# Strassen-style projection pairs: product order, weight-block loads and raw-ring depth reworked after a slot deadlock

A Trainium2 kernel in Tile, reviewed for correctness before it was run.

## The reference

~~~python
import jax, jax.numpy as jnp
from jax import lax
import numpy as np
D_MODEL = 2048
BATCH = 1
SEQ = 512
DEPTH = 1
CHUNK = 64
N_PREV = 8
N_BAND = N_PREV + 1
MEM_LEN = 256
HEAD_DIM = 128
W_A = 512
CONV_WIDTH = 3
H_B = 8
W_B = H_B * HEAD_DIM
H_M = 4
W_M = H_M * HEAD_DIM
N_BRANCH = 3
MAX_REL = 256
EPS = 1e-6
SPLIT_SIZES = (W_A, W_A, W_A, W_A,
               W_B, W_B, W_B, W_B,
               W_M, W_M,
               D_MODEL, D_MODEL, D_MODEL)
N_IN = sum(SPLIT_SIZES)
kernel_name = "hybrid_gated_conv_chunkattn_memory"
def rms_norm(x, g):
    xf = x.astype(jnp.float32)
    y = xf * lax.rsqrt(jnp.mean(xf * xf, axis=-1, keepdims=True) + EPS)
    return (y * g.astype(jnp.float32)).astype(x.dtype)
def short_conv_mixer(b, c, xin, conv_w):
    u = c * xin
    s = u.shape[1]
    up = jnp.pad(u, ((0, 0), (CONV_WIDTH - 1, 0), (0, 0)))
    y = up[:, 0:s] * conv_w[0]
    for tap in range(1, CONV_WIDTH):
        y = y + up[:, tap:tap + s] * conv_w[tap]
    return b * y
def relative_bias(rel_table):
    j = jnp.arange(N_BAND, dtype=jnp.int32)[:, None, None]
    iq = jnp.arange(CHUNK, dtype=jnp.int32)[None, :, None]
    ik = jnp.arange(CHUNK, dtype=jnp.int32)[None, None, :]
    rel = (N_PREV - j) * CHUNK + iq - ik
    idx = jnp.clip(rel, -MAX_REL, MAX_REL) + MAX_REL
    bias = rel_table[idx]
    return jnp.transpose(bias, (3, 1, 0, 2))[:, None]
def chunk_band_attention(q, k, v, q_g, k_g, rel_table):
    bsz, s, h, dh = q.shape
    nc = s // CHUNK
    q = rms_norm(q, q_g) * (dh ** -0.5)
    k = rms_norm(k, k_g)
    qc = q.reshape(bsz, nc, CHUNK, h, dh)
    pad = ((0, 0), (N_PREV, 0), (0, 0), (0, 0), (0, 0))
    kp = jnp.pad(k.reshape(bsz, nc, CHUNK, h, dh), pad)
    vp = jnp.pad(v.reshape(bsz, nc, CHUNK, h, dh), pad)
    scores = jnp.stack([jnp.einsum('bnqhd,bnkhd->bhnqk', qc, kp[:, j:j + nc])
                        for j in range(N_BAND)], axis=4).astype(jnp.float32)
    scores = scores + relative_bias(rel_table).astype(jnp.float32)
    valid = (jnp.arange(nc)[:, None] - N_PREV + jnp.arange(N_BAND)[None, :]) >= 0
    scores = jnp.where(valid.reshape(1, 1, nc, 1, N_BAND, 1), scores, -1e30)
    p = jax.nn.softmax(scores.reshape(bsz, h, nc, CHUNK, N_BAND * CHUNK), axis=-1)
    p = p.reshape(bsz, h, nc, CHUNK, N_BAND, CHUNK).astype(v.dtype)
    out = jnp.einsum('bhnqk,bnkhd->bnqhd', p[:, :, :, :, 0], vp[:, 0:nc])
    for j in range(1, N_BAND):
        out = out + jnp.einsum('bhnqk,bnkhd->bnqhd', p[:, :, :, :, j], vp[:, j:j + nc])
    return out.reshape(bsz, s, h * dh)
def memory_attention(q, mk, mv, q_g, k_g):
    bsz, s, h, dh = q.shape
    q = rms_norm(q, q_g) * (dh ** -0.5)
    mk = rms_norm(mk, k_g)
    sc = jnp.einsum('bshd,bmhd->bhsm', q, mk).astype(jnp.float32)
    p = jax.nn.softmax(sc, axis=-1).astype(mv.dtype)
    return jnp.einsum('bhsm,bmhd->bshd', p, mv).reshape(bsz, s, h * dh)
def setup_inputs(seed: int = 0) -> dict:
    key = jax.random.key(seed)
    ks = jax.random.split(key, 20)
    f32 = jnp.float32
    nrm = lambda k, shape, scale: jax.random.normal(k, shape, f32) * scale
    return {
        "x": nrm(ks[0], (BATCH, SEQ, D_MODEL), 1.0),
        "mem": nrm(ks[1], (BATCH, MEM_LEN, D_MODEL), 1.0),
        "norm_g": 1.0 + nrm(ks[2], (DEPTH, D_MODEL), 0.02),
        "w_in": nrm(ks[3], (DEPTH, D_MODEL, N_IN), D_MODEL ** -0.5),
        "b_gate": nrm(ks[4], (DEPTH, N_BRANCH, D_MODEL), 0.02),
        "conv_w": nrm(ks[5], (DEPTH, CONV_WIDTH, W_A), CONV_WIDTH ** -0.5),
        "q_norm_g": 1.0 + nrm(ks[6], (DEPTH, HEAD_DIM), 0.02),
        "k_norm_g": 1.0 + nrm(ks[7], (DEPTH, HEAD_DIM), 0.02),
        "rel_table": nrm(ks[8], (DEPTH, 2 * MAX_REL + 1, H_B), 0.5),
        "mem_norm_g": 1.0 + nrm(ks[9], (DEPTH, D_MODEL), 0.02),
        "w_mem_kv": nrm(ks[10], (DEPTH, D_MODEL, 2 * W_M), D_MODEL ** -0.5),
        "mq_norm_g": 1.0 + nrm(ks[11], (DEPTH, HEAD_DIM), 0.02),
        "mk_norm_g": 1.0 + nrm(ks[12], (DEPTH, HEAD_DIM), 0.02),
        "w_branch_a": nrm(ks[13], (DEPTH, W_A, D_MODEL), W_A ** -0.5),
        "w_branch_b": nrm(ks[14], (DEPTH, W_B, D_MODEL), W_B ** -0.5),
        "w_branch_m": nrm(ks[15], (DEPTH, W_M, D_MODEL), W_M ** -0.5),
        "w_out": nrm(ks[16], (DEPTH, D_MODEL, D_MODEL), (2.0 * DEPTH * D_MODEL) ** -0.5),
    }
def reference(x, mem, norm_g, w_in, b_gate, conv_w, q_norm_g, k_norm_g, rel_table,
              mem_norm_g, w_mem_kv, mq_norm_g, mk_norm_g, w_branch_a, w_branch_b,
              w_branch_m, w_out):
    bsz, s, _ = x.shape
    offsets = np.cumsum(SPLIT_SIZES)[:-1].tolist()
    for l in range(DEPTH):
        h = rms_norm(x, norm_g[l])
        proj = h @ w_in[l]
        (a_b, a_c, a_x, a_z, q, k, v, b_z, mq, m_z,
         g_a, g_b, g_m) = jnp.split(proj, offsets, axis=-1)
        ya = short_conv_mixer(a_b, a_c, a_x, conv_w[l]) * jax.nn.silu(a_z)
        ya = ya @ w_branch_a[l]
        yb = chunk_band_attention(q.reshape(bsz, s, H_B, HEAD_DIM),
                                  k.reshape(bsz, s, H_B, HEAD_DIM),
                                  v.reshape(bsz, s, H_B, HEAD_DIM),
                                  q_norm_g[l], k_norm_g[l], rel_table[l])
        yb = (yb * jax.nn.silu(b_z)) @ w_branch_b[l]
        mkv = rms_norm(mem, mem_norm_g[l]) @ w_mem_kv[l]
        mk, mv = jnp.split(mkv, 2, axis=-1)
        ym = memory_attention(mq.reshape(bsz, s, H_M, HEAD_DIM),
                              mk.reshape(bsz, MEM_LEN, H_M, HEAD_DIM),
                              mv.reshape(bsz, MEM_LEN, H_M, HEAD_DIM),
                              mq_norm_g[l], mk_norm_g[l])
        ym = (ym * jax.nn.silu(m_z)) @ w_branch_m[l]
        merged = (jax.nn.sigmoid(g_a + b_gate[l, 0]) * ya
                  + jax.nn.sigmoid(g_b + b_gate[l, 1]) * yb
                  + jax.nn.sigmoid(g_m + b_gate[l, 2]) * ym)
        x = x + merged @ w_out[l]
    return x
_drawn_inputs = setup_inputs
def setup_inputs(seed=0):
    import zlib
    import numpy as np
    out = dict(_drawn_inputs(seed))
    spreads = {}
    factors = {'norm_g': 5.846,
     'b_gate': 8.0,
     'q_norm_g': 64.0,
     'k_norm_g': 64.0,
     'rel_table': 35.968,
     'mem_norm_g': 64.0,
     'mq_norm_g': 64.0,
     'mk_norm_g': 64.0}
    for name, (base, spread) in spreads.items():
        noise = np.random.default_rng([zlib.crc32(name.encode()), seed]).standard_normal(out[name].shape)
        drawn = base * np.exp(spread * noise) if base else spread * noise
        out[name] = __import__('jax').numpy.asarray(drawn.astype(out[name].dtype))
    for name, factor in factors.items():
        out[name] = (out[name] * factor).astype(out[name].dtype)
    return out
~~~

## The kernel before

This version deadlocked:

~~~text
DeadlockException: Deadlock detected!
Tile raw_q_222_656 (needed by I-657, InstDMACopy from kernel.py::38) is waiting for a slot of tag 'raw' of pool 'ring' (bufs=10); all of that tag's slots are held by raw_q_110_464, raw_q_111_499, raw_q_112_510, raw_q_113_520, raw_q_120_497, raw_q_121_508, raw_q_122_518, raw_q_123_532, raw_q_220_606, raw_q_221_631.
If the tiles on a line above must be live at the same time, raise bufs= for their tag or give some of them another tag.
  line 740, in kernel: with tile.TileContext(nc) as tc:
~~~

~~~python
import heapq
from contextlib import ExitStack
import numpy as np
import concourse.bass as bass
import concourse.tile as tile
from concourse import mybir
from concourse.masks import make_identity
from concourse._compat import with_exitstack
F32 = mybir.dt.float32
F32R = mybir.dt.float32r
AF = mybir.ActivationFunctionType
ALU = mybir.AluOpType
AX = mybir.AxisListType
PSUM = bass.MemoryType.PSUM
P = 128
D = 2048
S = 512
MEM = 256
NK = D // P
NT = S // P
NMT = MEM // P
DH = 128
HB = 8
HM = 4
KB = 2
EPS = 1e-6
NEG = -1.0e30
ZLEN = 639
A_B, A_C, A_X, A_Z = 0, 512, 1024, 1536
C_Q, C_K, C_V, C_BZ = 2048, 3072, 4096, 5120
C_MQ, C_MZ = 6144, 6656
G_A, G_B, G_M = 7168, 9216, 11264
class Engine:
    def __init__(self, tc, engine):
        self.tc, self.engine, self.last = tc, engine, None
    def __getattr__(self, op):
        def call(*args, **kwargs):
            ins = getattr(self.engine, op)(*args, **kwargs)
            if self.last is not None:
                dep = mybir.DependencyInfo(mybir.DependencyClass.NoSync, mybir.DependencyReason.DATA)
                self.tc.add_manual_dep(ins.ins, self.last, dep, reason="in order")
            self.last = ins.ins.name
            return ins
        return call
class Step:
    def __init__(self, mm, split=None):
        self.mm, self.split = mm, split
        self.loads, self.adds, self.post = [], [], []
@with_exitstack
def trunk_layer(ctx: ExitStack, tc, x, mem, gx, gm, w_in, w_kv, bg, cw, hg, relz, w_a, w_b, w_m, w_o, out):
    nc = tc.nc
    PE, ACT, DVE = Engine(tc, nc.tensor), Engine(tc, nc.scalar), Engine(tc, nc.vector)
    POOL, SP = Engine(tc, nc.gpsimd), Engine(tc, nc.sync)
    cst = ctx.enter_context(tc.tile_pool(name="cst", bufs=1))
    big = ctx.enter_context(tc.tile_pool(name="big", bufs=1))
    ring = ctx.enter_context(tc.tile_pool(name="ring", bufs=10))
    wst = ctx.enter_context(tc.tile_pool(name="wst", bufs=3))
    cel = ctx.enter_context(tc.tile_pool(name="cel", bufs=10))
    hds = ctx.enter_context(tc.tile_pool(name="hds", bufs=1))
    sml = ctx.enter_context(tc.tile_pool(name="sml", bufs=3))
    psp = ctx.enter_context(tc.tile_pool(name="psp", bufs=8, space=PSUM))
    dram = ctx.enter_context(tc.tile_pool(name="dram", bufs=1, space=bass.MemoryType.DRAM))
    ident = cst.tile([P, P], F32, name="ident")
    make_identity(nc, ident)
    mhalf = cst.tile([P, 8], F32, name="mhalf")
    DVE.memset(mhalf, -0.5)
    gm_sb = cst.tile([P, NK], F32, name="gm_sb")
    gx_sb = cst.tile([P, NK], F32, name="gx_sb")
    cw_sb = cst.tile([P, 3, 4], F32, name="cw_sb")
    hg_sb = cst.tile([P, 4], F32, name="hg_sb")
    qg = cst.tile([P, 4], F32, name="qg")
    junk = cst.tile([P, S], mybir.dt.bfloat16, name="junk")
    rm = [cst.tile([P, 1], F32, name=f"rm{t}") for t in range(NMT)]
    def slot(i, name, shape=(P, 4, S), dtype=F32):
        return big.tile(list(shape), dtype, tag=f"s{i}", name=name)
    def cell(name, shape=(P, S)):
        return cel.tile(list(shape), F32, tag="c", name=name)
    def wide(name, shape=(P, 2, S)):
        return hds.tile(list(shape), F32, tag="pp", name=name, bufs=2)
    def raw_tile(name, shape=(P, KB, S)):
        return ring.tile(list(shape), F32, tag="raw", name=name)
    def bank(name, shape=(P, S)):
        return psp.tile(list(shape), F32, tag="ps", name=name)
    steps, later, todo, at = [], [], [], {}
    clock, seq, budget = [0], [0], [0.0]
    LOAD, SPLIT, TASK = 6, 2, 1.35
    def after(n, fn):
        seq[0] += 1
        heapq.heappush(later, (clock[0] + n, seq[0], fn))
    def at_step(i, fn):
        at.setdefault(i, []).append(fn)
    def task(cost, fn):
        todo.append((cost, fn))
    def run_steps():
        for i in range(-LOAD, len(steps)):
            clock[0] = i
            if i + LOAD < len(steps):
                for fn in steps[i + LOAD].loads:
                    fn()
            if i >= 0:
                for fn in steps[i].adds:
                    fn()
            if 0 <= i + SPLIT < len(steps) and steps[i + SPLIT].split:
                steps[i + SPLIT].split()
            if i >= 0:
                steps[i].mm()
                for fn in steps[i].post:
                    fn()
            for fn in at.pop(i, []):
                fn()
            while later and later[0][0] <= i:
                heapq.heappop(later)[2]()
            budget[0] = min(budget[0] + TASK, TASK)
            while todo and budget[0] > 0:
                cost, fn = todo.pop(0)
                budget[0] -= cost
                fn()
        flush()
    def flush():
        while later or todo:
            if later:
                clock[0] = max(clock[0], later[0][0])
                heapq.heappop(later)[2]()
            else:
                todo.pop(0)[1]()
    def rstd_of(ss, n, scale, name, r=None):
        v = sml.tile([P, n], F32, tag="rv", name=f"v_{name}")
        DVE.tensor_scalar(v, ss, scale, EPS, ALU.mult, ALU.add)
        if r is None:
            r = sml.tile([P, n], F32, tag="rr", name=f"r_{name}")
        POOL.tensor_tensor(r, v, mhalf[:, :n], op=ALU.pow)
        t = sml.tile([P, n], F32, tag="rt", name=f"t_{name}")
        DVE.tensor_mul(t, r, r)
        DVE.tensor_mul(t, t, v)
        DVE.tensor_scalar(t, t, -0.5, 1.5, ALU.mult, ALU.add)
        DVE.tensor_mul(r, r, t)
        return r
    def squares(xt, name):
        ss4 = sml.tile([P, 4], F32, tag="ss4", name=f"ss4_{name}")
        for j in range(4):
            ACT.activation(junk, xt[:, j, :], AF.Square, accum_out=ss4[:, j:j + 1])
        return ss4
    def row_rstd(ss4, name, r=None):
        ss = sml.tile([P, 1], F32, tag="ss", name=f"ss_{name}")
        DVE.tensor_reduce(ss, ss4, axis=AX.X, op=ALU.add)
        return rstd_of(ss, 1, 1.0 / D, name, r)
    def split(hi, lo, f):
        ACT.copy(hi, f)
        DVE.tensor_tensor(lo, f, hi.bitcast(F32), op=ALU.subtract)
    def split_w(raw, name):
        hi = wst.tile([P, KB, S], F32R, tag="whi", name=f"whi_{name}")
        lo = wst.tile([P, KB, S], F32R, tag="wlo", name=f"wlo_{name}")
        split(hi, lo, raw)
        return hi, lo
    def load(src, name):
        raw = raw_tile(f"raw_{name}")
        SP.dma_start(raw, src.rearrange("(k p) n -> p k n", p=P))
        return raw
    def products(banks, w, acts, first, last, cont=False):
        whi, wlo = w
        for kk in range(KB):
            for t, ps in enumerate(banks):
                hi, lo = acts(kk, t)
                for i, (l, r) in enumerate(((hi, whi), (hi, wlo), (lo, whi))):
                    PE.matmul(ps, l, r[:, kk, :], start=first and kk == 0 and i == 0,
                              stop=last and kk == KB - 1 and i == 2, skip_group_check=cont)
    def slab(name, src, nk, act, nt, done):
        state = {}
        n = nk // KB
        for c in range(n):
            def do_load(c=c):
                state["raw", c] = load(src[c * KB * P:(c + 1) * KB * P, :], f"{name}_{c}")
            def do_split(c=c):
                state["w", c] = split_w(state["raw", c], f"{name}_{c}")
            def mm(c=c):
                if c == 0:
                    state["ps"] = [bank(f"ps_{name}_{t}") for t in range(nt)]
                products(state["ps"], state["w", c], lambda kk, t: act(c * KB + kk, t), c == 0, c == n - 1)
            st = Step(mm, do_split)
            st.loads.append(do_load)
            if c == n - 1:
                st.post.append(lambda: [done(t, state["ps"][t]) for t in range(nt)])
            steps.append(st)
    ORDER = ("P1", "P5", "P6", "P3", "P7", "P2", "P4")
    LEFT = {"P1": "A11", "P5": "S1", "P6": "S2", "P3": "S4", "P7": "S3", "P2": "A12", "P4": "A22"}
    def pair(name, left, w, done, bias=None, pool=()):
        n = NK // 2 // KB
        s0 = len(steps)
        raw, ps, cs, st8 = {}, {}, {}, {}
        def loader(b, kh, nh, c):
            def fn():
                raw[b, c] = load(w(kh, nh, c), f"{name}_{b}{c}")
            return fn
        def sub(what, dst, a, b, c):
            eng = POOL if what in pool else DVE
            return lambda: eng.tensor_tensor(raw[dst, c], raw[a, c], raw[b, c], op=ALU.subtract)
        source = {"P1": "11", "P5": "11", "P6": "11", "P3": "22", "P7": "12", "P2": "21", "P4": "21"}
        key = {"P1": "X", "P5": "Z", "P6": "Y", "P3": "Z", "P7": "Y", "P2": "V", "P4": "Y"}
        def bias_of(i):
            return st8["bias"][i]
        def evac(p):
            b = ps[key[p]]
            new = lambda what: [cell(f"{what}_{name}{t}") for t in range(2)]
            if p == "P1":
                if bias is None:
                    cs["a"] = cs["b"] = new("pa")
                    for t in range(2):
                        ACT.copy(cs["a"][t], b[t])
                else:
                    cs["a"], cs["b"] = new("pa"), new("pb")
                    for t in range(2):
                        DVE.tensor_tensor(cs["a"][t], b[t], bias_of(0), op=ALU.add)
                        DVE.tensor_tensor(cs["b"][t], b[t], bias_of(1), op=ALU.add)
            if p == "P5":
                cs["f"] = new("pf")
                for t in range(2):
                    DVE.tensor_tensor(cs["f"][t], b[t], cs["b"][t], op=ALU.add)
            if p == "P6":
                cs["e"] = new("pe") if bias is None else cs["b"]
                for t in range(2):
                    DVE.tensor_tensor(cs["e"][t], b[t], cs["b"][t], op=ALU.add)
            if p == "P3":
                for t in range(2):
                    DVE.tensor_tensor(cs["e"][t], b[t], cs["e"][t], op=ALU.add)
                done(1, 0, cs["e"])
            if p == "P7":
                for t in range(2):
                    DVE.tensor_tensor(cs["f"][t], b[t], cs["f"][t], op=ALU.add)
                done(1, 2, cs["f"])
            if p == "P2":
                cs["g"] = new("pg")
                for t in range(2):
                    DVE.tensor_tensor(cs["g"][t], b[t], cs["a"][t], op=ALU.add)
                done(0, 0, cs["g"])
            if p == "P4":
                for t in range(2):
                    DVE.tensor_tensor(cs["a"][t], b[t], cs["a"][t], op=ALU.add)
                done(0, 2, cs["a"])
        for p in ORDER:
            for c in range(n):
                def do_split(p=p, c=c):
                    st8["w", p, c] = split_w(raw[source[p], c], f"{name}_{p}_{c}")
                def mm(p=p, c=c):
                    k = key[p]
                    if k not in ps:
                        ps[k] = [bank(f"ps{k}_{name}_{t}") for t in range(2)]
                    hi, lo = left(LEFT[p])
                    opens = p in ("P1", "P5", "P2", "P6")
                    def acts(kk, t):
                        kt, ts = c * KB + kk, slice(t * P, (t + 1) * P)
                        return hi[:, kt, ts], lo[:, kt, ts]
                    products(ps[k], st8["w", p, c], acts, opens and c == 0, c == n - 1, not opens)
                st = Step(mm, do_split)
                if c == n - 1:
                    st.post.append(lambda p=p: evac(p))
                steps.append(st)
        for c in range(n):
            steps[s0 + c].loads.append(loader("11", 0, 0, c))
            steps[s0 + 1 + c].loads.append(loader("12", 0, 1, c))
            steps[s0 + 7 + c].loads.append(loader("22", 1, 1, c))
            steps[s0 + 19 + c].loads.append(loader("21", 1, 0, c))
            steps[s0 + c].adds.append(sub("T1", "11", "12", "11", c))
            steps[s0 + 5 + c].adds.append(sub("T2", "11", "22", "11", c))
            steps[s0 + (10, 12, 14, 16)[c] - (2 if "T3" in pool else 0)].adds.append(sub("T3", "12", "22", "12", c))
            steps[s0 + (20, 21, 22, 24)[c] - (1 if "T4" in pool else 0)].adds.append(sub("T4", "21", "21", "11", c))
        if bias is not None:
            def load_bias():
                st8["bias"] = bias()
            at_step(s0 - 2, load_bias)
    S_OF = {"A11": (0, 1), "S1": (2, 3), "S2": (4, 5), "S4": (6, 7), "S3": (8, 9), "A12": (10, 11), "A22": (12, 13)}
    def piece(dst, src, t, j):
        SP.dma_start(dst[:, j, :], src[t * P:(t + 1) * P, j * S:(j + 1) * S])
    SP.dma_start(gm_sb, gm)
    mraw = [slot(8 + t, f"mem{t}") for t in range(NMT)]
    xraw = [slot((13, 12, 3, 2)[t], f"x{t}") for t in range(NT)]
    mT = []
    def first_loads(j):
        for t in range(NMT):
            piece(mraw[t], mem, t, j)
    first_loads(0)
    def mem_piece(t, k4):
        if not mT:
            for i in range(2):
                mT.append(slot(4 + i, f"mT{i}", (P, 8, MEM)))
        pt = bank(f"pt_mem{t}_{k4}", (P, 4, P))
        for j in range(4):
            PE.transpose(pt[:, j, :], mraw[t][:, k4, j * P:(j + 1) * P], ident)
        j = (k4 % 2) * 4
        DVE.tensor_tensor(mT[k4 // 2][:, j:j + 4, t * P:(t + 1) * P], pt,
                          gm_sb[:, 4 * k4:4 * k4 + 4].unsqueeze(2).broadcast_to([P, 4, P]), op=ALU.mult)
    def mem_rstd(t):
        row_rstd(squares(mraw[t], f"mem{t}"), f"mem{t}", rm[t])
    def heads_out(name, cells, t0, gcol, dst):
        st = {}
        n = len(cells)
        def sq(i, h2):
            if "ss" not in st:
                st["ss"] = sml.tile([P, 8], F32, tag="ss8", name=f"ss_{name}{t0}")
            for h in (2 * h2, 2 * h2 + 1):
                ACT.activation(junk[:, :DH], cells[i][:, h * DH:(h + 1) * DH], AF.Square,
                               accum_out=st["ss"][:, 4 * i + h:4 * i + h + 1])
        def rstd():
            st["r"] = rstd_of(st["ss"][:, :4 * n], 4 * n, 1.0 / DH, f"{name}{t0}")
        def scale(i):
            for h in range(4):
                hs = cells[i][:, h * DH:(h + 1) * DH]
                ACT.mul(hs, hs, st["r"][:, 4 * i + h:4 * i + h + 1])
        def turn(i):
            pt = bank(f"pq_{name}{t0 + i}", (P, 4, P))
            for h in range(4):
                PE.transpose(pt[:, h, :], cells[i][:, h * DH:(h + 1) * DH], ident)
            qt = cell(f"qt_{name}{t0 + i}", (P, 4, P))
            ACT.mul(qt, pt, gcol)
            after(2, lambda: SP.dma_start(dst(t0 + i), qt))
        for i in range(n):
            task(0.9, lambda i=i: sq(i, 0))
            task(0.9, lambda i=i: sq(i, 1))
        task(2.7, rstd)
        for i in range(n):
            task(1.1, lambda i=i: scale(i))
        for i in range(n):
            task(1.0, lambda i=i: turn(i))
    mk_d = dram.tile([P, HM, MEM], F32, name="mk_d")
    v_d = dram.tile([P, HB + HM, NT, DH], F32, name="v_d")
    mk_c = []
    def kv_steps():
        st = {"ps": {}}
        for c in range(NK // KB):
            for half in range(2):
                def do_load(c=c, half=half):
                    st["raw", c, half] = load(w_kv[c * KB * P:(c + 1) * KB * P, half * S:(half + 1) * S], f"kv{half}_{c}")
                def mm(c=c, half=half):
                    if c == 0:
                        st["ps"][half] = [bank(f"ps_kv{half}_{t}") for t in range(NMT)]
                    for k in range(c * KB, (c + 1) * KB):
                        for t, ps in enumerate(st["ps"][half]):
                            PE.matmul(ps, mT[k // 8][:, k % 8, t * P:(t + 1) * P], st["raw", c, half][:, k % KB, :],
                                      start=k == 0, stop=k == NK - 1)
                s = Step(mm)
                s.loads.append(do_load)
                if c == NK // KB - 1:
                    def post(half=half):
                        cells = []
                        for t in range(NMT):
                            kv = cell(f"kv{half}_{t}")
                            ACT.mul(kv, st["ps"][half][t], rm[t])
                            cells.append(kv)
                            if half:
                                after(2, lambda t=t, kv=kv: SP.dma_start(v_d[:, HB:, t, :], kv.rearrange("p (h d) -> p h d", d=DH)))
                        if not half:
                            heads_out("mk", cells, 0, hg_sb[:, 3:4], lambda t: mk_d[:, :, t * P:(t + 1) * P])
                    s.post.append(post)
                steps.append(s)
    kv_steps()
    for j in range(1, 4):
        steps[j - 1].loads.append(lambda j=j: first_loads(j))
    steps[2].loads.append(lambda: [SP.dma_start(d, s) for d, s in ((gx_sb, gx), (hg_sb, hg), (cw_sb, cw))])
    for i in range(16):
        steps[3 + i // 2].loads.append(lambda i=i: piece(xraw[i // 4], x, i // 4, i % 4))
    for k4 in range(4):
        at_step((-3, 0, 3, 5)[k4], lambda k4=k4: [mem_piece(t, k4) for t in range(NMT)])
    for t in range(NMT):
        at_step(9 + t, lambda t=t: mem_rstd(t))
    at_step(5, lambda: DVE.tensor_scalar_mul(qg, hg_sb, float(DH) ** -0.5))
    class Blocks:
        def __init__(self, pre, slots, place):
            self.pre, self.slots, self.place, self.at, self.part = pre, slots, place, {}, {}
        def f(self, key, i):
            if key == (1, 1):
                if key not in self.part:
                    self.part[key] = [wide(f"{self.pre}f_11{j}", (P, 4, MEM)) for j in range(2)]
                return self.part[key][i]
            if key not in self.part:
                name = self.pre + "f_" + "".join(map(str, key))
                self.part[key] = slot(self.place[key], name, (P, 8, MEM))
            return self.part[key][:, 4 * i:4 * i + 4, :]
        def split(self, b, i, key):
            if b not in self.at:
                self.at[b] = [slot(n, f"{self.pre}{b}_{w}", (P, 8, MEM), F32R)
                              for n, w in zip(self.slots[b], ("hi", "lo"))]
            rows = slice(4 * i, 4 * i + 4)
            split(self.at[b][0][:, rows, :], self.at[b][1][:, rows, :], self.f(key, i))
        def combine(self, d, a, b, op, i):
            DVE.tensor_tensor(self.f(d, i), self.f(a, i), self.f(b, i), op=op)
        def do(self, what, i):
            if what == "s1":
                self.combine("S12", (0, 1), (1, 1), ALU.add, i)
            elif what == "s2":
                self.combine("S12", "S12", (0, 0), ALU.subtract, i)
            elif what == "s4":
                self.combine("S4", (1, 0), "S12", ALU.subtract, i)
            elif what == "s3":
                self.combine((0, 1), (0, 0), (0, 1), ALU.subtract, i)
            else:
                key = {"A11": (0, 0), "S1": "S12", "S2": "S12", "S4": "S4", "S3": (0, 1), "A12": (1, 0), "A22": (1, 1)}
                self.split(what, i, key[what])
        def left(self, b):
            return self.at[b]
    H = Blocks("h", S_OF, {(0, 0): 7, (0, 1): 13, (1, 0): 6, "S12": 12, "S4": 13})
    def x_norm(t):
        r = row_rstd(squares(xraw[t], f"x{t}"), f"x{t}")
        for j in range(4):
            if j % 2:
                ACT.mul(xraw[t][:, j, :], xraw[t][:, j, :], r)
            else:
                DVE.tensor_scalar_mul(xraw[t][:, j, :], xraw[t][:, j, :], r)
    def x_turn(t, k4):
        pt = bank(f"pt_x{t}_{k4}", (P, 4, P))
        for j in range(4):
            PE.transpose(pt[:, j, :], xraw[t][:, k4, j * P:(j + 1) * P], ident)
        DVE.tensor_tensor(H.f((k4 // 2, t // 2), k4 % 2)[:, :, (t % 2) * P:(t % 2 + 1) * P], pt,
                          gx_sb[:, 4 * k4:4 * k4 + 4].unsqueeze(2).broadcast_to([P, 4, P]), op=ALU.mult)
    for t in range(NT):
        b = 2 + 2 * t
        at_step(b, lambda t=t: x_norm(t))
        at_step(b + 1, lambda t=t: [x_turn(t, 0), x_turn(t, 1)])
        at_step(b + 2, lambda t=t: [x_turn(t, 2), x_turn(t, 3)])
    for i in range(2):
        for n, what in ((6 + i, "A11"), (8 + i, "A12"), (11, "s1"), (12, "s3"), (13, "S3"), (14, "S1"), (15, "s2"),
                        (16, "s4"), (17 + i, "S4"), (19 + i, "S2"), (22 + i, "A22")):
            at_step(n, lambda i=i, what=what: H.do(what, i))
    def w_pair(src, c0, c1=None):
        cols = (c0, c0 + S if c1 is None else c1)
        def w(kh, nh, c):
            r = (kh * NK // 2 + c * KB) * P
            return src[r:r + KB * P, cols[nh]:cols[nh] + S]
        return w
    qk_d = dram.tile([P, HB, 2, S], F32, name="qk_d")
    mq_d = dram.tile([P, HM, S], F32, name="mq_d")
    z_d = dram.tile([P, HB + HM, NT, DH], F32, name="z_d")
    yo_d = dram.tile([P, HB + HM, NT, DH], F32, name="yo_d")
    y_d = dram.tile([P, 4, S], F32, name="y_d")
    wt_d = dram.tile([P, 4, S], F32, name="wt_d")
    g_d = [dram.tile([P, NT, D], F32, name=f"g_d{b}") for b in "abm"]
    def spill(dst, cells, t0, n=2):
        for i, c in enumerate(cells):
            after(n, lambda i=i, c=c: SP.dma_start(dst(t0 + i), by_head(c)))
    def of_heads(d, h0, t):
        return d[:, h0:h0 + 4, t, :]
    def by_head(c):
        return c.rearrange("p (h d) -> p h d", d=DH)
    def qk_done(name, gcol, i):
        def done(half, t0, cells):
            heads_out(f"{name}{half}", cells, t0, gcol, lambda t: qk_d[:, 4 * half:4 * half + 4, i, t * P:(t + 1) * P])
        return done
    def silu(c, name):
        sg = cell(f"sg_{name}")
        ACT.activation(sg, c, AF.Sigmoid)
        DVE.tensor_mul(c, c, sg)
    def v_done(half, t0, cells):
        spill(lambda t: of_heads(v_d, 4 * half, t), cells, t0)
    def silu_out(cells, t0, dst, name):
        for i, c in enumerate(cells):
            task(0.7, lambda i=i, c=c: [silu(c, name), after(2, lambda: SP.dma_start(dst(t0 + i), by_head(c)))])
    def bz_done(half, t0, cells):
        silu_out(cells, t0, lambda t: of_heads(z_d, 4 * half, t), "bz")
    def mqz_done(half, t0, cells):
        if half:
            silu_out(cells, t0, lambda t: of_heads(z_d, HB, t), "mz")
        else:
            heads_out("mq", cells, t0, qg[:, 2:3], lambda t: mq_d[:, :, t * P:(t + 1) * P])
    pair("q", H.left, w_pair(w_in, C_Q), qk_done("q", qg[:, 0:1], 0))
    pair("k", H.left, w_pair(w_in, C_K), qk_done("k", hg_sb[:, 1:2], 1))
    pair("v", H.left, w_pair(w_in, C_V), v_done)
    kept, uT = {}, []
    def turned(c, name, put):
        pt = bank(f"pt_{name}", (P, 4, P))
        for j in range(4):
            PE.transpose(pt[:, j, :], c[:, j * P:(j + 1) * P], ident)
        put(pt)
    def conv():
        for j in range(4):
            u = uT[j // 2][:, j % 2, :]
            y = cell(f"cv{j}")
            ACT.mul(y, u, cw_sb[:, 2, j:j + 1])
            DVE.scalar_tensor_tensor(y[:, 1:], u[:, :S - 1], cw_sb[:, 1, j:j + 1], y[:, 1:], ALU.mult, ALU.add)
            DVE.scalar_tensor_tensor(y[:, 2:], u[:, :S - 2], cw_sb[:, 0, j:j + 1], y[:, 2:], ALU.mult, ALU.add)
            after(3, lambda j=j, y=y: SP.dma_start(y_d[:, j, :], y))
    def u_turn(t, c):
        if not uT:
            uT.extend(wide(f"uT{i}") for i in range(2))
        def put(pt):
            for i in range(2):
                ACT.copy(uT[i][:, :, t * P:(t + 1) * P], pt[:, 2 * i:2 * i + 2, :])
        turned(c, f"u{t}", put)
        if t == NT - 1:
            task(1.5, conv)
    def cx_done(half, t0, cells):
        for i, c in enumerate(cells):
            t = t0 + i
            if half:
                kept["x", t] = c
            else:
                def go(t=t, c=c):
                    DVE.tensor_mul(c, c, kept["x", t])
                    task(0.8, lambda: u_turn(t, c))
                task(0.1, go)
    def w_turn(t, c):
        def put(pt):
            wt = cell(f"wt{t}", (P, 4, P))
            ACT.copy(wt, pt)
            after(2, lambda: SP.dma_start(wt_d[:, :, t * P:(t + 1) * P], wt))
        turned(c, f"w{t}", put)
    def bz_conv_done(half, t0, cells):
        for i, c in enumerate(cells):
            t = t0 + i
            if half:
                kept["z", t] = c
                task(0.7, lambda c=c: silu(c, "az"))
            else:
                def go(t=t, c=c):
                    DVE.tensor_mul(c, c, kept["z", t])
                    task(0.8, lambda: w_turn(t, c))
                task(0.1, go)
    pair("cx", H.left, w_pair(w_in, A_C, A_X), cx_done)
    pair("bz", H.left, w_pair(w_in, C_BZ), bz_done)
    pair("mqz", H.left, w_pair(w_in, C_MQ), mqz_done)
    pair("az", H.left, w_pair(w_in, A_B, A_Z), bz_conv_done)
    n_g = len(steps)
    def gate_pair(br, i, gc):
        bi = "abm".index(br)
        def bias():
            b = [cell(f"bg_{br}{i}_{j}") for j in range(2)]
            for j in range(2):
                c0 = (2 * i + j) * S
                SP.dma_start(b[j], bg[bi:bi + 1, c0:c0 + S].broadcast_to([P, S]))
            return b
        def done(half, t0, cells):
            for k, c in enumerate(cells):
                after(1, lambda k=k, c=c: SP.dma_start(
                    g_d[bi][:, t0 + k, (2 * i + half) * S:(2 * i + half + 1) * S], c))
        pair(f"g{br}{i}", H.left, w_pair(w_in, gc + 2 * S * i), done, bias, ("T3", "T4"))
    for br, gc in (("a", G_A), ("b", G_B), ("m", G_M)):
        for i in range(2):
            gate_pair(br, i, gc)
    n_h = len(steps)
    units = [(h, t) for h in range(HB + HM) for t in range(NT)]
    EVERY, LAG_T, LAG_V = 3, 2, 4
    hd = {}
    live = {}
    def take_qk(h):
        qk = hds.tile([P, 2, S], F32, tag="qk", name=f"qk{h}")
        if h < HB:
            SP.dma_start(qk, qk_d[:, h, :, :])
            bias = hds.tile([P, S], F32, tag="bias", name=f"bias{h}")
            skew = dram.tile([P, ZLEN], F32, tag="skew", name=f"skew{h}", bufs=2)
            SP.dma_start(skew, relz[h:h + 1, :].broadcast_to([P, ZLEN]))
            SP.dma_start(bias, bass.AP(tensor=skew.tensor, offset=skew.offset + 127, ap=[[ZLEN - 1, P], [1, S]]))
            DVE.memset(bias[0:64, S - 64:], NEG)
            hd["bias", h] = bias
        else:
            SP.dma_start(qk[:, 0, :], mq_d[:, h - HB, :])
            SP.dma_start(qk[:, 1, :MEM], mk_d[:, h - HB, :])
        hd["qk", h] = qk
    def take_v(h):
        n = NT if h < HB else NMT
        v = hds.tile([P, NT, DH], F32, tag="v", name=f"v{h}")
        z = hds.tile([P, NT, DH], F32, tag="z", name=f"z{h}", bufs=2)
        SP.dma_start(v[:, :n, :], v_d[:, h, :n, :])
        SP.dma_start(z, z_d[:, h, :, :])
        hd["v", h], hd["z", h] = v, z
    def scores(u):
        h, t = units[u]
        n = (t + 1) * P if h < HB else MEM
        qk = hd["qk", h]
        ps = bank(f"psc{u}")
        PE.matmul(ps[:, :n], qk[:, 0, t * P:(t + 1) * P], qk[:, 1, :n], start=True, stop=True)
        pp = wide(f"p{u}")
        p = pp[:, 0, :n]
        nm = sml.tile([P, 1], F32, tag="nm", name=f"nm{u}")
        rs = sml.tile([P, 1], F32, tag="rs", name=f"rs{u}")
        if h < HB:
            DVE.tensor_tensor_reduce(p, ps[:, :n], hd["bias", h][:, S - n:], -1.0, 3.0e38, ALU.add, ALU.min, nm)
            ACT.activation(p, p, AF.Exp, bias=nm, scale=-1.0, accum_out=rs)
        else:
            DVE.tensor_reduce(nm, ps[:, :n], axis=AX.X, op=ALU.max, negate=True)
            ACT.activation(p, ps[:, :n], AF.Exp, bias=nm, accum_out=rs)
        live[u] = (pp, rs, n)
        if t == NT - 1 and h + 1 < HB + HM:
            take_qk(h + 1)
    def turn(u):
        pp, rs, n = live[u]
        pt = bank(f"ptp{u}")
        for kt in range(n // P):
            PE.transpose(pt[:, kt * P:(kt + 1) * P], pp[:, 0, kt * P:(kt + 1) * P], ident)
        DVE.reciprocal(rs, rs)
        ACT.copy(pp[:, 1, :n], pt[:, :n])
    def values(u):
        h, t = units[u]
        pp, rs, n = live.pop(u)
        v, z = hd["v", h], hd["z", h]
        po = bank(f"po{u}", (P, DH))
        for kt in range(n // P):
            PE.matmul(po, pp[:, 1, kt * P:(kt + 1) * P], v[:, kt, :], start=(kt == 0), stop=(kt == n // P - 1))
        DVE.scalar_tensor_tensor(z[:, t, :], po, rs, z[:, t, :], ALU.mult, ALU.mult)
        if t == NT - 1:
            after(1, lambda: SP.dma_start(yo_d[:, h, :, :], z))
            if h + 1 < HB + HM:
                take_v(h + 1)
    at_step(n_g - 3, lambda: [take_qk(0), take_v(0)])
    for u in range(len(units)):
        i = n_g + EVERY * u
        at_step(i, lambda u=u: scores(u))
        at_step(i + LAG_T, lambda u=u: turn(u))
        at_step(i + LAG_V, lambda u=u: values(u))
    ysp, yin = {}, {}
    def y_in(name, h0, a):
        yin[name] = slot(a, f"{name}_in", (P, 4, NT, DH))
        SP.dma_start(yin[name], yo_d[:, h0:h0 + 4, :, :])
    def y_turn(name, t, a, b):
        if name not in ysp:
            ysp[name] = (slot(a, f"{name}_hi", dtype=F32R), slot(b, f"{name}_lo", dtype=F32R))
        pt = bank(f"pt_{name}{t}", (P, 4, P))
        for j in range(4):
            PE.transpose(pt[:, j, :], yin[name][:, j, t, :], ident)
        ts = slice(t * P, (t + 1) * P)
        hi, lo = ysp[name][0][:, :, ts], ysp[name][1][:, :, ts]
        ACT.copy(hi, pt)
        DVE.tensor_tensor(lo, pt, hi.bitcast(F32), op=ALU.subtract)
    for name, h0, s_in, n, a, b in (("yb0", 0, 0, -20, 2, 3), ("yb1", 4, 1, -16, 4, 5), ("ym", HB, 0, -12, 6, 7)):
        at_step(n_h + (n - 4 if name != "ym" else n - 1), lambda name=name, h0=h0, s_in=s_in: y_in(name, h0, s_in))
        for t in range(NT):
            at_step(n_h + n + t, lambda name=name, t=t, a=a, b=b: y_turn(name, t, a, b))
    yc = {}
    def ya_in():
        yc["y"], yc["w"] = slot(1, "yT"), slot(0, "wT")
        SP.dma_start(yc["y"], y_d[:, :, :])
        SP.dma_start(yc["w"], wt_d[:, :, :])
        ysp["ya"] = (slot(8, "ya_hi", dtype=F32R), slot(9, "ya_lo", dtype=F32R))
    def ya_of(i):
        a = yc["y"][:, 2 * i:2 * i + 2, :]
        DVE.tensor_mul(a, a, yc["w"][:, 2 * i:2 * i + 2, :])
        split(ysp["ya"][0][:, 2 * i:2 * i + 2, :], ysp["ya"][1][:, 2 * i:2 * i + 2, :], a)
    at_step(n_h - 8, ya_in)
    for i in range(2):
        at_step(n_h - 4 + i, lambda i=i: ya_of(i))
    def act_y(names):
        def act(k, t):
            hi, lo = ysp[names[k // 4]]
            ts = slice(t * P, (t + 1) * P)
            return hi[:, k % 4, ts], lo[:, k % 4, ts]
        return act
    mg = {}
    M_SLOT = (10, 11, 12, 13)
    def branch(br, n, src, nk, names, first, end):
        bi = "abm".index(br)
        ns = slice(n * S, (n + 1) * S)
        g = {}
        s0 = len(steps)
        def get_g():
            for t in range(NT):
                g[t] = cell(f"g_{br}{n}_{t}")
                SP.dma_start(g[t], g_d[bi][:, t, ns])
        def sigmoid():
            for t in range(NT):
                ACT.activation(g[t], g[t], AF.Sigmoid)
        def done(t, ps):
            if first:
                if t == 0:
                    mg[n] = slot(M_SLOT[n], f"mg{n}")
                DVE.tensor_tensor(mg[n][:, t, :], ps, g[t], op=ALU.mult)
                return
            DVE.tensor_tensor(g[t], ps, g[t], op=ALU.mult)
            DVE.tensor_tensor(mg[n][:, t, :], mg[n][:, t, :], g[t], op=ALU.add)
            if end is not None:
                after(1, lambda: end(n, t))
        slab(f"w{br}{n}", src[:, ns], nk, act_y(names), NT, done)
        at_step(len(steps) - 4, get_g)
        at_step(len(steps) - 2, sigmoid)
    M = Blocks("m", {"A11": (8, 9), "S1": (2, 3), "S2": (4, 5), "S4": (6, 7), "S3": (0, 13), "A12": (11, 1),
                     "A22": (10, 12)}, {(0, 0): 0, (0, 1): 1, (1, 0): 10, "S12": 11, "S4": 12})
    def m_turn(n, t):
        pt = bank(f"pt_m{n}_{t}", (P, 4, P))
        for j in range(4):
            PE.transpose(pt[:, j, :], mg[n][:, t, j * P:(j + 1) * P], ident)
        ACT.copy(M.f((n // 2, t // 2), n % 2)[:, :, (t % 2) * P:(t % 2 + 1) * P], pt)
    n_c = len(steps)
    for n in range(4):
        branch("a", n, w_a, 4, ("ya",), True, None)
        branch("m", n, w_m, HM, ("ym",), False, None)
        branch("b", n, w_b, HB, ("yb0", "yb1"), False, m_turn)
    n_o = len(steps)
    for n, what, i in ((-7, "A11", 0), (-6, "A11", 1), (-2, "s1", 0), (1, "s1", 1), (1, "S1", 0), (1, "S1", 1),
                       (3, "s2", 0), (3, "s2", 1), (4, "s4", 0), (4, "S2", 0), (5, "s4", 1), (5, "S2", 1),
                       (7, "S4", 0), (8, "S4", 1), (10, "s3", 0), (10, "s3", 1), (11, "S3", 0), (12, "S3", 1),
                       (14, "A12", 0), (15, "A12", 1), (18, "A22", 0), (19, "A22", 1)):
        at_step(n_o + n, lambda what=what, i=i: M.do(what, i))
    def out_pair(i):
        xs = {}
        def done(half, t0, cells):
            ns = slice((2 * i + half) * S, (2 * i + half + 1) * S)
            for k, c in enumerate(cells):
                ts = slice((t0 + k) * P, (t0 + k + 1) * P)
                xr = xs.pop((half, t0 + k))
                DVE.tensor_tensor(c, c, xr, op=ALU.add)
                SP.dma_start(out[ts, ns], c)
        def get_x(half, t0):
            ns = slice((2 * i + half) * S, (2 * i + half + 1) * S)
            for t in (t0, t0 + 1):
                xs[half, t] = cell(f"xr{i}")
                SP.dma_start(xs[half, t], x[t * P:(t + 1) * P, ns])
        s0 = len(steps)
        pair(f"o{i}", M.left, w_pair(w_o, 2 * S * i), done, pool=("T3", "T4"))
        for n, args in ((15, (1, 0)), (19, (1, 2)), (23, (0, 0)), (27, (0, 2))):
            steps[s0 + n].loads.append(lambda args=args: get_x(*args))
    for i in range(2):
        out_pair(i)
    run_steps()
def kernel(x, mem, norm_g, w_in, b_gate, conv_w, q_norm_g, k_norm_g, rel_table,
           mem_norm_g, w_mem_kv, mq_norm_g, mk_norm_g, w_branch_a, w_branch_b, w_branch_m, w_out):
    import concourse.bacc as bacc
    from concourse.bass_utils import run_bass_kernel_spmd as run
    def cols(v, n):
        return np.ascontiguousarray(np.asarray(v).reshape(n, P).T)
    rev = np.asarray(rel_table)[0, ::-1, :].T
    relz = np.concatenate([np.repeat(rev[:, :1], 255, axis=1), rev[:, :384]], axis=1)
    ins = {
        "x": np.asarray(x)[0],
        "mem": np.asarray(mem)[0],
        "gx": cols(norm_g, NK),
        "gm": cols(mem_norm_g, NK),
        "w_in": np.asarray(w_in)[0],
        "w_kv": np.asarray(w_mem_kv)[0],
        "bg": np.asarray(b_gate)[0],
        "cw": np.asarray(conv_w)[0].reshape(3, 4, P).transpose(2, 0, 1),
        "hg": np.stack([np.asarray(g)[0] for g in (q_norm_g, k_norm_g, mq_norm_g, mk_norm_g)], axis=1),
        "relz": relz,
        "w_a": np.asarray(w_branch_a)[0],
        "w_b": np.asarray(w_branch_b)[0],
        "w_m": np.asarray(w_branch_m)[0],
        "w_o": np.asarray(w_out)[0],
    }
    nc = bacc.Bacc("TRN2", target_bir_lowering=False, num_devices=1, dynamic_dma_scratch_size=2048)
    arrays, args = {}, []
    for name, a in ins.items():
        a = np.ascontiguousarray(a)
        arrays[f"in_{name}"] = a
        args.append(nc.dram_tensor(f"in_{name}", a.shape, mybir.dt.from_np(a.dtype), kind="ExternalInput").ap())
    args.append(nc.dram_tensor("out_y", (S, D), F32, kind="ExternalOutput").ap())
    with tile.TileContext(nc) as tc:
        trunk_layer(tc, *args)
    r = run(nc, [arrays], core_ids=[0])
    return r.results[0]["out_y"].reshape(1, S, D)
~~~

## The change

The change removes the stall in which `11`, `12` and `22` weight blocks all had to sit in the raw ring together. The `22` block is loaded twice: first as a short-lived `22t`, consumed at once by T2 and T3, and later as `22` for product P3. P7 now runs before P3, so the `12` blocks retire earlier and make room for `22` and `21`. The ring grows to 11 slots: eight for `11` and `12`, and three for the streaming block.

~~~diff
--- before.py
+++ after.py
@@ -52,9 +52,9 @@
     PE, ACT, DVE = Engine(tc, nc.tensor), Engine(tc, nc.scalar), Engine(tc, nc.vector)
     POOL, SP = Engine(tc, nc.gpsimd), Engine(tc, nc.sync)
     cst = ctx.enter_context(tc.tile_pool(name="cst", bufs=1))
     big = ctx.enter_context(tc.tile_pool(name="big", bufs=1))
-    ring = ctx.enter_context(tc.tile_pool(name="ring", bufs=10))
+    ring = ctx.enter_context(tc.tile_pool(name="ring", bufs=11))
     wst = ctx.enter_context(tc.tile_pool(name="wst", bufs=3))
     cel = ctx.enter_context(tc.tile_pool(name="cel", bufs=10))
     hds = ctx.enter_context(tc.tile_pool(name="hds", bufs=1))
     sml = ctx.enter_context(tc.tile_pool(name="sml", bufs=3))
@@ -180,9 +180,9 @@
             st.loads.append(do_load)
             if c == n - 1:
                 st.post.append(lambda: [done(t, state["ps"][t]) for t in range(nt)])
             steps.append(st)
-    ORDER = ("P1", "P5", "P6", "P3", "P7", "P2", "P4")
+    ORDER = ("P1", "P5", "P6", "P7", "P3", "P2", "P4")
     LEFT = {"P1": "A11", "P5": "S1", "P6": "S2", "P3": "S4", "P7": "S3", "P2": "A12", "P4": "A22"}
     def pair(name, left, w, done, bias=None, pool=()):
         n = NK // 2 // KB
         s0 = len(steps)
@@ -256,13 +256,14 @@
                 steps.append(st)
         for c in range(n):
             steps[s0 + c].loads.append(loader("11", 0, 0, c))
             steps[s0 + 1 + c].loads.append(loader("12", 0, 1, c))
-            steps[s0 + 7 + c].loads.append(loader("22", 1, 1, c))
-            steps[s0 + 19 + c].loads.append(loader("21", 1, 0, c))
+            steps[s0 + 6 + c].loads.append(loader("22t", 1, 1, c))
+            steps[s0 + 14 + c].loads.append(loader("22", 1, 1, c))
+            steps[s0 + 18 + c].loads.append(loader("21", 1, 0, c))
             steps[s0 + c].adds.append(sub("T1", "11", "12", "11", c))
-            steps[s0 + 5 + c].adds.append(sub("T2", "11", "22", "11", c))
-            steps[s0 + (10, 12, 14, 16)[c] - (2 if "T3" in pool else 0)].adds.append(sub("T3", "12", "22", "12", c))
+            steps[s0 + 5 + c].adds.append(sub("T2", "11", "22t", "11", c))
+            steps[s0 + 5 + c].adds.append(sub("T3", "12", "22t", "12", c))
             steps[s0 + (20, 21, 22, 24)[c] - (1 if "T4" in pool else 0)].adds.append(sub("T4", "21", "21", "11", c))
         if bias is not None:
             def load_bias():
                 st8["bias"] = bias()
~~~

## The check

The check is the build for the chip, then a run in the instruction-level simulator with its race detector on. The run must end, and the outputs must be finite and agree with the reference within bounds. The ways it can end:

A. it passes
B. a data race: two accesses to the same memory (SBUF, PSUM or DRAM) that nothing orders, a PSUM bank conflict among them
C. a semaphore race: a wait that different increments can meet, or an increment or clear that is not ordered with a wait and can change what the wait sees
D. deadlock or hang: instructions wait on each other for ever, whether the build finds the cycle, the simulator stops, or the run times out
E. NaN or inf turns up in an output or on the way
F. wrong values: finite, but they differ from the reference by more than the check allows
G. a read of memory that was never written or still holds another tile's data, or an access out of bounds
H. the build refuses the kernel: no space, an operand or instruction that the hardware rules do not allow, or a check of the builder such as low-precision accumulation
I. the chip stops the program with an error

## The review, before the run

**Algebra.** Swapping P3 and P7 is safe. P5 and P3 share the Z banks; P6, P7 and P4 share Y. `evac` still gives e = P1+P6+P5+P3 and f = P1+P5+P6+P7. T2 and T3 read `22t`, and P3 reads an unmodified `22`. `done(1, 2)` now precedes `done(1, 0)`; every consumer indexes by t, and conv is triggered only from half 0.

**Weight order.** T1 is at s0+c, T2 and T3 at s0+5+c. The P6 split is at s0+6+c, the P7 split at s0+10+c, and the P3 split at s0+14+c. T4 still follows the P2 split. Safe.

**Raw ring.** Eight long-lived blocks plus `22t_0..2` fill 11 slots. `22t_3`, issued in iteration s0+3, waits for T2_0 and T3_0 in iteration s0+5. SP is in order, so no work before those subtractions may need a later SP load. `take_qk` falls at offsets 9, 21, 5, 17, 1, 13, 25 modulo 28. The offset-5 call comes after the adds, so its `DVE.memset(bias...)` cannot block T2_0. Later `22` and `21` loads peak at exactly 11. Safe.

**Cells.** Task backlog peaks at 10 in the v pair, where each `qt` takes the slot its transposed cell frees. The out pair also peaks at 10. `get_x` for (1,2) runs at s0+13, before its use at s0+15. Safe.

**PSUM.** Z lives until s0+19 and V opens at s0+20. A pair holds about four banks plus transients. Safe.

**Big slots at the end of the gate pairs: least trust.** Slot handoff is timed by hand against the old product order. `S_OF` puts S4 in slots 6 and 7, and `LEFT` gives S4 to P3. The last gate pair starts at n_h-28. P3 used to occupy steps n_h-16..n_h-13; it now occupies n_h-12..n_h-9.

The tuple `("ym", HB, 0, -12, 6, 7)` is unchanged. `y_turn("ym", 0)` therefore runs in iteration n_h-12 and first-writes slot 6 with `ACT.copy(hi, pt)`. hS4_hi still holds that slot until the last P3 matmul at step n_h-9.

- That matmul needs its weight split, issued in iteration n_h-11 because SPLIT = 2.
- The split starts with `ACT.copy(hi, f)`.
- `Engine` chains every ACT instruction in code order, so this copy sits behind the ym copy.

The ym copy waits for slot 6, slot 6 waits for the P3 matmul, the matmul waits for the split, and the split waits for the ym copy. Tag s6 has bufs=1, so nothing breaks this cycle.

The other handoffs hold: yb0 takes S1's slots after P5 ends at n_h-21, yb1 takes S2's after n_h-17, and ya takes S3's after P7. In the out pairs, S3 is split at n_o+11 and n_o+12, just before P7 at n_o+12 and n_o+14.

**Space: the second doubt.** Big is 112 KiB, ring 44, wst 24, cel 20 and hds 20, giving 220 KiB. Constants and small tiles padded to 32 bytes add about 2.6 KiB, for roughly 227,936 bytes per partition. The Trainium skill's "SBUF — State Buffer" page gives 224 KiB active less the DMA scratch. If `dynamic_dma_scratch_size=2048` is bytes per partition, 227,328 remain and the pools are about 600 bytes over. The outcome depends on how the builder counts that scratch and on when it checks. The slot cycle depends on neither.

**Races and numerics.** Tile orders the data accesses and the arithmetic is unchanged, so nothing new arises there.

A 2%, B 1%, C 1%, D 54%, E 1%, F 1%, G 1%, H 38%, I 1%

Forecast: D

## The result

The version was refused by the build.

~~~text
ValueError: Not enough space for pool "sml" with 0.75 kb per partition, max_allocated=0 in MemoryType.SB. There was 0 kb per partition left
  Pool allocated at kernel.py:60
  line 742, in kernel: trunk_layer(tc, *args)
~~~

## The repair

A later version passed the same check. Against the failing version:

~~~diff
--- before.py
+++ after.py
@@ -53,7 +53,7 @@
     POOL, SP = Engine(tc, nc.gpsimd), Engine(tc, nc.sync)
     cst = ctx.enter_context(tc.tile_pool(name="cst", bufs=1))
     big = ctx.enter_context(tc.tile_pool(name="big", bufs=1))
-    ring = ctx.enter_context(tc.tile_pool(name="ring", bufs=11))
+    ring = ctx.enter_context(tc.tile_pool(name="ring", bufs=10))
     wst = ctx.enter_context(tc.tile_pool(name="wst", bufs=3))
     cel = ctx.enter_context(tc.tile_pool(name="cel", bufs=10))
     hds = ctx.enter_context(tc.tile_pool(name="hds", bufs=1))
@@ -542,23 +542,23 @@
     def take_qk(h):
         qk = hds.tile([P, 2, S], F32, tag="qk", name=f"qk{h}")
         if h < HB:
-            SP.dma_start(qk, qk_d[:, h, :, :])
+            ACT.dma_start(qk, qk_d[:, h, :, :])
             bias = hds.tile([P, S], F32, tag="bias", name=f"bias{h}")
             skew = dram.tile([P, ZLEN], F32, tag="skew", name=f"skew{h}", bufs=2)
-            SP.dma_start(skew, relz[h:h + 1, :].broadcast_to([P, ZLEN]))
-            SP.dma_start(bias, bass.AP(tensor=skew.tensor, offset=skew.offset + 127, ap=[[ZLEN - 1, P], [1, S]]))
+            ACT.dma_start(skew, relz[h:h + 1, :].broadcast_to([P, ZLEN]))
+            ACT.dma_start(bias, bass.AP(tensor=skew.tensor, offset=skew.offset + 127, ap=[[ZLEN - 1, P], [1, S]]))
             DVE.memset(bias[0:64, S - 64:], NEG)
             hd["bias", h] = bias
         else:
-            SP.dma_start(qk[:, 0, :], mq_d[:, h - HB, :])
-            SP.dma_start(qk[:, 1, :MEM], mk_d[:, h - HB, :])
+            ACT.dma_start(qk[:, 0, :], mq_d[:, h - HB, :])
+            ACT.dma_start(qk[:, 1, :MEM], mk_d[:, h - HB, :])
         hd["qk", h] = qk
     def take_v(h):
         n = NT if h < HB else NMT
         v = hds.tile([P, NT, DH], F32, tag="v", name=f"v{h}")
         z = hds.tile([P, NT, DH], F32, tag="z", name=f"z{h}", bufs=2)
-        SP.dma_start(v[:, :n, :], v_d[:, h, :n, :])
-        SP.dma_start(z, z_d[:, h, :, :])
+        ACT.dma_start(v[:, :n, :], v_d[:, h, :n, :])
+        ACT.dma_start(z, z_d[:, h, :, :])
         hd["v", h], hd["z", h] = v, z
     def scores(u):
         h, t = units[u]
@@ -595,7 +595,7 @@
             PE.matmul(po, pp[:, 1, kt * P:(kt + 1) * P], v[:, kt, :], start=(kt == 0), stop=(kt == n // P - 1))
         DVE.scalar_tensor_tensor(z[:, t, :], po, rs, z[:, t, :], ALU.mult, ALU.mult)
         if t == NT - 1:
-            after(1, lambda: SP.dma_start(yo_d[:, h, :, :], z))
+            after(1, lambda: ACT.dma_start(yo_d[:, h, :, :], z))
             if h + 1 < HB + HM:
                 take_v(h + 1)
     at_step(n_g - 3, lambda: [take_qk(0), take_v(0)])
@@ -618,7 +618,7 @@
         hi, lo = ysp[name][0][:, :, ts], ysp[name][1][:, :, ts]
         ACT.copy(hi, pt)
         DVE.tensor_tensor(lo, pt, hi.bitcast(F32), op=ALU.subtract)
-    for name, h0, s_in, n, a, b in (("yb0", 0, 0, -20, 2, 3), ("yb1", 4, 1, -16, 4, 5), ("ym", HB, 0, -12, 6, 7)):
+    for name, h0, s_in, n, a, b in (("yb0", 0, 0, -20, 2, 3), ("yb1", 4, 1, -16, 4, 5), ("ym", HB, 0, -12, 8, 9)):
         at_step(n_h + (n - 4 if name != "ym" else n - 1), lambda name=name, h0=h0, s_in=s_in: y_in(name, h0, s_in))
         for t in range(NT):
             at_step(n_h + n + t, lambda name=name, t=t, a=a, b=b: y_turn(name, t, a, b))
@@ -627,7 +627,7 @@
         yc["y"], yc["w"] = slot(1, "yT"), slot(0, "wT")
         SP.dma_start(yc["y"], y_d[:, :, :])
         SP.dma_start(yc["w"], wt_d[:, :, :])
-        ysp["ya"] = (slot(8, "ya_hi", dtype=F32R), slot(9, "ya_lo", dtype=F32R))
+        ysp["ya"] = (slot(6, "ya_hi", dtype=F32R), slot(7, "ya_lo", dtype=F32R))
     def ya_of(i):
         a = yc["y"][:, 2 * i:2 * i + 2, :]
         DVE.tensor_mul(a, a, yc["w"][:, 2 * i:2 * i + 2, :])
@@ -668,7 +668,7 @@
         slab(f"w{br}{n}", src[:, ns], nk, act_y(names), NT, done)
         at_step(len(steps) - 4, get_g)
         at_step(len(steps) - 2, sigmoid)
-    M = Blocks("m", {"A11": (8, 9), "S1": (2, 3), "S2": (4, 5), "S4": (6, 7), "S3": (0, 13), "A12": (11, 1),
+    M = Blocks("m", {"A11": (6, 7), "S1": (2, 3), "S2": (4, 5), "S4": (8, 9), "S3": (0, 13), "A12": (11, 1),
                      "A22": (10, 12)}, {(0, 0): 0, (0, 1): 1, (1, 0): 10, "S12": 11, "S4": 12})
     def m_turn(n, t):
         pt = bank(f"pt_m{n}_{t}", (P, 4, P))
~~~

## Which parts matter

Each of these was run through the same check:

- the repair without its part at lines 553 to 561 (from `SP.dma_start(qk[:, 0, :], mq_d[:, h - HB, :])`) of the failing version: passed the check
- the repair without its part at lines 598 to 598 (from `after(1, lambda: SP.dma_start(yo_d[:, h, :, :], z))`) of the failing version: passed the check
- only the part of the repair at lines 56 to 56 (from `ring = ctx.enter_context(tc.tile_pool(name="ring", bufs=11))`) of the failing version: deadlocked ("DeadlockException: Deadlock detected! / Tile raw_ga1_22t3_5762 (needed by I-5763, InstDMACopy from kernel.py::38) is waiting for a slot of tag 'raw' of pool 'ring' (bufs=10); all of that tag's slots are held by raw_ga1_110_5520, raw_ga1_111_5545, raw_ga1_112_5577, raw_ga1_113_5606, raw_ga1_120_5543, raw_ga1_121_5575, raw_ga1_122_5604, raw_ga1_123_5634, raw_ga1_22t1_5712, raw_ga1_22t2_5736. / If the tiles on a line above must be live at the same time, raise bufs= for their tag or give some of them another tag.")
- the repair without its part at lines 545 to 549 (from `SP.dma_start(qk, qk_d[:, h, :, :])`) of the failing version: deadlocked ("DeadlockException: Deadlock detected! / Tile raw_ga1_22t3_5762 (needed by I-5763, InstDMACopy from kernel.py::38) is waiting for a slot of tag 'raw' of pool 'ring' (bufs=10); all of that tag's slots are held by raw_ga1_110_5520, raw_ga1_111_5545, raw_ga1_112_5577, raw_ga1_113_5606, raw_ga1_120_5543, raw_ga1_121_5575, raw_ga1_122_5604, raw_ga1_123_5634, raw_ga1_22t1_5712, raw_ga1_22t2_5736. / If the tiles on a line above must be live at the same time, raise bufs= for their tag or give some of them another tag.")
- the repair without its part at lines 621 to 621 (from `for name, h0, s_in, n, a, b in (("yb0", 0, 0, -20, 2, 3), ("yb1", 4, 1`) of the failing version: deadlocked ("DeadlockException: Deadlock detected! / Tile ym_hi_9015 (needed by I-9022, InstTensorCopy from kernel.py::38) is waiting for a slot of tag 's6' of pool 'big' (bufs=1); all of that tag's slots are held by hS4_hi_627. / Tile wT_9118 (needed by I-9120, InstDMACopy from kernel.py::38) is waiting for a slot of tag 's0' of pool 'big' (bufs=1); all of that tag's slots are held by ym_in_8997.")
- the repair without its part at lines 630 to 671 (from `ysp["ya"] = (slot(8, "ya_hi", dtype=F32R), slot(9, "ya_lo", dtype=F32R`) of the failing version: deadlocked ("DeadlockException: Deadlock detected! / Tile ya_hi_9121 (needed by I-9202, InstTensorCopy from kernel.py::38) is waiting for a slot of tag 's8' of pool 'big' (bufs=1); all of that tag's slots are held by ym_hi_9015. / If the tiles on a line above must be live at the same time, raise bufs= for their tag or give some of them another tag.")

## Why

**The refusal is arithmetic.** Bytes per partition, with small tiles padded to 32:

| pool | bytes |
|---|---|
| cst | 1,888 |
| big, 14 slots of 8,192 | 114,688 |
| ring, 11 slots of 4,096 | 45,056 |
| wst, 2 tags × 3 × 4,096 | 24,576 |
| cel, 10 × 2,048 | 20,480 |
| hds | 20,480 |
| sml, 8 tags × 3 × 32 | 768 |

The 768 bytes of `sml` are the message's "0.75 kb", and line 60 is its pool. The total is 227,936. The Trainium skill's "SBUF — State Buffer" page gives 224 KiB active, less DMA scratch. If `dynamic_dma_scratch_size=2048` counts bytes per partition, 227,328 remain. The six pools before `sml` take 227,168, so at most 160 bytes are left. The message gives "0 kb". Without that reading, the runs still bracket the limit: the previous kernel got past the space check with 223,840, and 227,936 was refused. The only size change is `bufs=10` to `bufs=11`.

**Line 56 of the repair cures the refusal.** It gives back 4,096 bytes per partition. Alone, it ends in a deadlock, so the other needed lines answer further faults: one that ten slots bring with these loads, and one that the refusal hid.

**First further fault: the raw ring at ten slots.** Eight slots hold `11` and `12`, which leaves two for `22t`. `ga1` starts at s0 = n_g+28. In code order:

1. The `22t_3` load goes onto SP in iteration s0+3.
2. T2_0 and T3_0 run in the adds of s0+5, and their slot passes to `22t_2`.
3. `take_qk(3)` runs later in s0+5, since unit 11 falls at n_g+33. It puts the bias DMA on SP and `DVE.memset(bias[0:64, S - 64:], NEG)` on DVE.
4. T2_1 follows on DVE in s0+6.

`22t_3` waits for `22t_1`, which T2_1 must release. T2_1 is behind the memset, the memset needs the bias DMA, and that DMA is behind `22t_3` on SP. The holders printed, `22t1` and `22t2`, agree. Moving lines 545 to 549 to ACT takes the bias DMA out from behind the load. Without them the same deadlock returns.

**Second further fault: big slots after the reorder.** hS4_hi holds slot 6 during the gate pairs. The ym copy of iteration n_h-12 comes next and wants that slot. The last P3 weight split comes after it on ACT, in n_h-11, for the matmul at n_h-9. The ym copy waits for hS4_hi, whose last reader waits for the split behind that copy. The run without line 621 prints this wait. The `wT` wait on `ym_in` in that message follows from it: `ym_in` came first, and its last transposes are stalled.

Line 621 moves ym to slots 8 and 9, which S3 leaves after P7. Lines 630 to 671 must then move ya to 6 and 7. Without them ya_hi, later in code, waits for ym_hi in slot 8. The `M` swap lets merged A11 follow ya, which ends before ym. Undoing that swap alone was not run.

**Not needed:** lines 553 to 561, and line 598, each passed when left out. Leaving out both together was not run. At eleven slots with enough space, the ym cycle should still occur by the code; not run.

## On a chip

The build stops before any program exists, so the space fault cannot reach a chip as written. The Trainium skill's "SBUF — State Buffer" page takes the DMA-descriptor scratch out of the 224 KiB. 227,936 bytes are fewer than 224 KiB, so on the per-partition reading an excess of at least 608 bytes would fall in that reserve; what that would do is not shown.

## The review in hindsight

The review had the cause and the numbers, "roughly 227,936 bytes per partition" and "227,328 remain", yet forecast D and left H at 38%. Its slot-6 cycle was real: the run without line 621 prints that wait. It was not the first failure.

The step that went wrong was leaving open "how the builder counts that scratch and on when it checks". Both could be narrowed by reading. The earlier deadlock was reported at `with tile.TileContext(nc) as tc:`, because scheduling happens when that context exits. The pools are entered through `ctx`, which `@with_exitstack` closes inside `trunk_layer`, before that exit. The traceback at `trunk_layer(tc, *args)` fits a space check made there, ahead of any slot deadlock.

On the scratch, the previous kernel's 223,840 bytes had got past the space check, though they exceed the default of about 208 KiB. The argument therefore appears to shrink the carveout, which the page states per partition. Two KiB per partition was the natural reading, and it leaves the kernel at least 608 bytes short.

The ring analysis holds by the code for eleven slots, though no run tested it. Its remark that the offset-5 `take_qk` comes after the adds is also why ten slots deadlock: there `22t_3` needs T2_1, one iteration later.

## What to carry to other kernels

When a change raises `bufs=`, add up every pool per partition, padding included, against the SBUF size less the DMA scratch; the pool named in the refusal may be a small late one rather than the one that grew. Ask which check the builder reaches first, since a space refusal can hide slot deadlocks. After reordering products, recount every hand-timed slot handoff, and look for a load waiting for a slot on an in-order queue ahead of a DMA that the slot's release needs.
